# A change to a kernel

A Trainium2 kernel in raw Bass. Each change is traced through the code before it is run; then its result is given, and at the end why.

## The inputs

From the reference program:

~~~python
D_MODEL = 1024
BATCH = 1
SEQ = 512
DEPTH = 1
DEC_BATCH = 8
DEC_SEQ = 4
PAST_LEN = 4096
PAGE_SIZE = 128
D_RNN = D_MODEL
N_LRU_BLOCKS = 16
LRU_BLOCK = D_RNN // N_LRU_BLOCKS
LRU_CONV_W = 4
LRU_C = 8.0
D_CONV = D_MODEL
CONF_CONV_W = 31
N_EXPERTS = 16
N_GROUPS = 4
EXPERTS_PER_GROUP = N_EXPERTS // N_GROUPS
TOP_K = 2
D_EXPERT = D_MODEL // 2
N_IN = 2 * D_RNN + 2 * D_CONV + 2 * D_MODEL
SPLITS = [D_RNN, 2 * D_RNN, 2 * D_RNN + D_CONV, 2 * D_RNN + 2 * D_CONV, 2 * D_RNN + 2 * D_CONV + D_MODEL]
RMS_EPS = 1e-6
LN_EPS = 1e-5
kernel_name = 'hawk_conformer_moe_adaln_step'
~~~

The reference program's inputs, by name, type and shape:

~~~text
x_prompt: float32 [1, 512, 1024]
x_sample: float32 [8, 4, 1024]
state_lru_h: float32 [1, 8, 1024]
state_lru_conv: float32 [1, 8, 3, 1024]
state_conf_conv: float32 [1, 8, 30, 1024]
c_prompt: float32 [1, 1024]
c_sample: float32 [8, 1024]
w_ada: float32 [1, 1024, 6144]
b_ada: float32 [1, 6144]
g_mix: float32 [1, 1024]
g_ffn: float32 [1, 1024]
w_in: float32 [1, 1024, 6144]
b_in: float32 [1, 6144]
lru_conv_w: float32 [1, 4, 1024]
lru_conv_b: float32 [1, 1024]
lru_wa: float32 [1, 16, 64, 64]
lru_ba: float32 [1, 1024]
lru_wx: float32 [1, 16, 64, 64]
lru_bx: float32 [1, 1024]
lru_lambda: float32 [1, 1024]
w_lru_o: float32 [1, 1024, 1024]
conf_conv_w: float32 [1, 31, 1024]
conf_conv_b: float32 [1, 1024]
conf_ln_g: float32 [1, 1024]
conf_ln_b: float32 [1, 1024]
w_conf_o: float32 [1, 1024, 1024]
w_out: float32 [1, 1024, 1024]
w_router: float32 [1024, 16]
b_router: float32 [16]
w_gate: float32 [1, 16, 1024, 512]
w_up: float32 [1, 16, 1024, 512]
w_down: float32 [1, 16, 512, 1024]
g_final: float32 [1024]
~~~

## The kernel

This version passes the check below. Parts that the changes do not touch are left out, as marked.

~~~python
from contextlib import ExitStack
import concourse.bass as bass
from concourse import mybir
F32 = mybir.dt.float32
F32R = mybir.dt.float32r
BF16 = mybir.dt.bfloat16
I32 = mybir.dt.int32
ALU = mybir.AluOpType
ACT = mybir.ActivationFunctionType
AX = mybir.AxisListType.X
P = 128
D = 1024
KC = D // P
TP = 512
NS, TS = 8, 4
TSAMP = NS * TS
T = TP + TSAMP
HALF = T // 2
NSEQ = 1 + NS
TILES = [P, P, P, P, TSAMP]
NT = len(TILES)
GC = 4
GW = GC * P
CT = 32
W3, W30 = 3, 30
NE, NG, EG = 16, 4, 4
DE = D // 2
CAP = P
MORE = (T - 1) // P
AHEAD = 3
EMPTY = 8
# ... lines 32 to 34 left out
MAX_OVER = 2 * T * 4 // (4 * P + 1)
# ... lines 36 to 38 left out
R_CB, R_LNG, R_LNB, R_BA, R_BX, R_LAM, R_GMIX, R_LB, R_BIN = 67, 68, 69, 70, 71, 72, 73, 74, 75
# ... lines 40 to 46 left out
def build(nc, a):
    stream = weight_stream()
    split_no, split_at = {}, []
    for n, (kind, g, c) in enumerate(stream):
        if kind in ("in", "lo"):
# ... lines 52 to 54 left out
    PIECE = KC * HW
    with ExitStack() as ctx:
        def sb(name, shape, dt=F32):
            return ctx.enter_context(nc.sbuf_tensor(name, shape, dt))
        def sem(name):
            return ctx.enter_context(nc.semaphore(name))
# ... lines 61 to 67 left out
        ring_a = sb("ring_a", [P, 6 * PIECE])
# ... lines 69 to 79 left out
        region_b = sb("region_b", [P, 12288])
# ... lines 81 to 91 left out
        def carve(region, at, dims):
            n = 1
            for d in dims:
                n *= d
            v = region[:, at:at + n]
            if len(dims) == 2:
                return v.rearrange("p (a b) -> p a b", a=dims[0])
            if len(dims) == 3:
                return v.rearrange("p (a b c) -> p a b c", a=dims[0], b=dims[1])
            return v
# ... lines 102 to 124 left out
        x1 = carve(region_b, 4352, (NT, D))
# ... lines 126 to 140 left out
        yb = carve(region_d, 4 * D, (2, D))
# ... lines 142 to 145 left out
        bg = [carve(region_e, m * T, (T,)) for m in range(GC - 1)] + [carve(region_d, 6528, (T,))]
        u_s = region_e[:, 1728:2176].rearrange("p (k s t) -> p k s t", k=KC, s=NS)
# ... lines 148 to 154 stand in the diff
        slot = [slot_a[:, :, :]] + [slot_c[:, i] for i in range(SLOTS - 1)]
        wg = carve(ring_a, 0, (KC, DE))
        wu = carve(ring_a, 4096, (KC, DE))
        wd = carve(ring_a, 8192, (DE // P, D))
# ... lines 159 to 175 left out
        eps_ln = sb("eps_ln", [P, 1])
        hst = sb("hst", [P, 2, GC * NS])
# ... lines 178 to 184 stand in the diff
        wr = sb("wr", [P, KC, NE])
        br = sb("br", [P, NE])
        zero_row = region_e[:, 0:D]
        iota_tmp = region_d[:, 8192:8192 + P].bitcast(I32)
# ... lines 189 to 195 stand in the diff
        rs = sb("rs", [P, 12, NT])
        gsb = region_b[:, 2 * D + 640:2 * D + 740].rearrange("p (j t g) -> p j t g", j=5, t=NT)
# ... lines 198 to 206 stand in the diff
        idx_ov = sb("idx_ov", [P, 1], I32)
        cnt = sb("cnt", [P, NE])
        ovf = region_b[:, 3 * D:3 * D + NE * MORE].rearrange("p (e j) -> p e j", j=MORE)
        ovr = region_b[:, 3 * D + 64:3 * D + 64 + 3 * NE * MORE].rearrange("p (a c) -> p a c", a=3)
        ovi = sb("ovi", [P, NE * MORE])
        ovm = [x.rearrange("p (k c) -> p k c", k=MAX_OVER) for x in
               (region_b[:, 11520:11520 + MAX_OVER * NE * MORE], region_c[:, 12288:12288 + MAX_OVER * NE * MORE])]
        ovk = sb("ovk", [P, MAX_OVER])
        ovt_f = sb("ovt_f", [P, 3, MAX_OVER])
        ovt = sb("ovt", [P, 1 + MAX_OVER], I32)
# ... lines 217 to 243 left out
        ssq_clear = sem("ssq_clear")
# ... lines 245 to 251 stand in the diff
        pool_step = sem("pool_step")
# ... lines 253 to 316 left out
        idx_ps = sem("idx_ps")
        idx_ok = sem("idx_ok")
# ... lines 319 to 332 left out
        y_act = sem("y_act")
# ... lines 334 to 346 stand in the diff
        outs_done = sem("outs_done")
# ... lines 348 to 353 left out
        piece_of = {key_n: n for n, key_n in enumerate(stream)}
# ... lines 355 to 387 left out
        def last_use(n):
            kind, g, c = stream[n]
# ... lines 390 to 407 left out
        class Chain:
            def __init__(self, eng, s):
                self.eng, self.s, self.n = eng, s, 0
            def do(self, ins):
                ins.then_inc(self.s, 1)
                self.n += 1
                return ins
            def wait(self):
                self.eng.wait_ge(self.s, self.n)
            def wait_but_one(self):
                self.eng.wait_ge(self.s, self.n - 1)
            def link(self, ins):
                self.do(ins)
                self.wait()
# ... lines 422 to 424 left out
        def _(sp):
            sp.dma_start(crow[0:1, :], a["c_prompt"]).then_inc(crow_in, 16)
            sp.dma_start(crow[1:NSEQ, :], a["c_sample"]).then_inc(crow_in, 16)
            def load(n):
                kind, g, c = stream[n]
# ... lines 430 to 458 left out
            for t in range(NT):
                sp.dma_start(xt[0:TILES[t], t, :], x_rows(t)).then_inc(x_in, 16)
# ... lines 461 to 475 left out
            sp.dma_start(br[:, :], a["b_router"].rearrange("(o n) -> o n", o=1).to_broadcast([P, NE]))\
              .then_inc(bd_in, 16)
# ... lines 478 to 485 stand in the diff
            load(2)
# ... lines 487 to 507 left out
            def spread(dst, j, done):
                src = mod_scr[:, j * D:(j + 1) * D]
                sp.dma_start(dst[:, 0, :], src[0:1, :].to_broadcast([P, D])).then_inc(done, 16)
# ... lines 511 to 526 left out
            for t in range(NT):
                sp.dma_start(x1[0:TILES[t], t, :], x_rows(t)).then_inc(x1_in, 16)
            sp.wait_ge(merged_ok, KC)
            spread(gt2_bc, 5, bc2_in)
            sp.dma_start(gffn_bc, a["g_ffn"].to_broadcast([P, D])).then_inc(bc2_in, 16)
# ... lines 532 to 552 left out
            n_over = sp.value_load(ovt[0:1, MAX_OVER:MAX_OVER + 1], min_val=0, max_val=MAX_OVER)
            with sp.If(n_over > 0):
                with sp.Fori(0, n_over) as k:
                    e = sp.value_load(ovt[0:1, bass.ds(k, 1)], min_val=0, max_val=NE - 1)
                    sp.wait_ge(ov_key, k + 1)
                    for w, src in ((wg, a["w_gate"]), (wu, a["w_up"])):
                        sp.dma_start(w, src[0, bass.ds(e, 1)].rearrange("e (p k) n -> p (e k) n", p=P))\
                          .then_inc(ov_w, 16)
                    sp.dma_start(wd, a["w_down"][0, bass.ds(e, 1)].rearrange("e (k p) n -> p (e k) n", p=P))\
# ... lines 562 to 567 stand in the diff
                sp.dma_start(dst, yo[0:TILES[t], t % 2, :]).then_inc(y_out[t % 2], 16)
            sp.wait_ge(y_out[0], 16 * 3)
# ... lines 570 to 574 left out
        def _(pool):
# ... lines 576 to 579 left out
            ch.wait()
            g.affine_select(out=ident[:, :], in_=ident[:, :], compare_op=ALU.not_equal, fill=1.0,
                            base=0, pattern=[[-1, P]], channel_multiplier=1).then_inc(consts, 1)
            g.affine_select(out=tri[:, :], in_=tri[:, :], compare_op=ALU.is_ge, fill=1.0,
                            base=0, pattern=[[-1, P]], channel_multiplier=1).then_inc(consts, 1)
# ... lines 585 to 589 left out
            g.memset(zero_row, 0.0).then_inc(zero_ok, 1)
            def table(dst, pattern, n, cm=0, base=0):
                r = dst.shape[0]
                ch.link(g.iota(iota_tmp[0:r, 0:n], pattern=pattern, base=base, channel_multiplier=cm))
                ch.link(g.tensor_copy(dst, iota_tmp[0:r, 0:n]))
# ... lines 595 to 601 stand in the diff
            table(ovi[:, :], [[1, NE * MORE]], NE * MORE)
            table(ovk[:, :], [[1, MAX_OVER]], MAX_OVER)
            table(ov4[:, :], [[MORE, NE]], NE)
# ... lines 605 to 635 left out
            pool.wait_ge(y_clear, 16)
# ... lines 637 to 682 left out
            def gather(e, s):
                g.indirect_dma_start(out=xg[s], out_offset=None, in_=hf_scr,
                                     in_offset=bass.IndirectOffsetOnAxis(ap=idx_i[:, e:e + 1], axis=0),
# ... lines 686 to 693 stand in the diff
                        pool.wait_ge(xgt_ps, e - XGS + 1)
                    pool.wait_ge(idx_ok, e + 1)
                    gather(e, e % XGS)
                if e >= XGS:
                    pool.wait_ge(y_act, e - XGS + 1)
                    store(e - XGS, (e - XGS) % 2)
            pool.wait_ge(y_store[0], 16 * (NE // 2))
            pool.wait_ge(y_store[1], 16 * (NE // 2))
            pool.wait_ge(ov_ok, 1)
            n_over = pool.value_load(ovt[0:1, MAX_OVER:MAX_OVER + 1], min_val=0, max_val=MAX_OVER)
            with pool.If(n_over > 0):
                with pool.Fori(0, n_over) as k:
                    pool.wait_ge(ov_idx, k + 1)
                    g.tensor_tensor(idx_vg[:, :], idx_vf[:, :], ovk[:, 0:1], ALU.add)
                    pool.drain()
                    g.tensor_copy(idx_ov[:, :], idx_vg[:, :])
                    pool.drain()
                    g.indirect_dma_start(out=xg[0], out_offset=None, in_=hf_scr,
                                         in_offset=bass.IndirectOffsetOnAxis(ap=idx_ov[:, :], axis=0),
# ... lines 713 to 729 stand in the diff
            ch = Chain(act, act_step)
            act.wait_ge(crow_in, 32)
            s_.activation(crow[0:NSEQ, :], crow[0:NSEQ, :], ACT.Silu).then_inc(csilu, 1)
# ... lines 733 to 735 left out
            for t in range(NT):
                n = TILES[t]
                s_.activation(junk1[0:n, :], xt[0:n, t, :], ACT.Square, accum_out=ssq[0:n, t:t + 1]).then_inc(ssq_ok, 1)
# ... lines 739 to 741 left out
            s_.activation(spt[:, 1, :], spt[:, 0, :], ACT.Exp, scale=-1.0).then_inc(sp_exp, 1)
            act.wait_ge(rms_ask, 1)
            s_.activation(nt1[:, :], ssq[:, :], ACT.Sqrt).then_inc(rms_sqrt, 1)
            act.wait_ge(rstd_ok, 1)
            for t in range(NT):
                n = TILES[t]
                s_.activation(xt[0:n, t, :], xt[0:n, t, :], ACT.Copy, scale=rstd[0:n, t:t + 1]).then_inc(xn_ok, 1)
            def split_hi(q):
# ... lines 750 to 755 left out
                s_.activation(w_hi[:, q % 2], raw[n % 2], ACT.Copy).then_inc(w_hi_ok, 1)
            split_hi(0)
            act.wait_ge(modt_ok, 1)
            def hm_first(t):
# ... lines 760 to 762 left out
                s_.activation(hm_hi[:, :, ts], hm[:, :, ts], ACT.Copy).then_inc(hm_hi_ok, 1)
# ... lines 764 to 774 left out
            def drain(n):
                kind, g, m = work[n]
                act.wait_ge(pairs, n + 1)
                if kind == "in":
                    k = (g % 2) * GC + m
                    bias = rt[:, k, R_BIN + g // 2:R_BIN + g // 2 + 1]
                    if g in (G_CA, G_CA + 1):
                        ins = s_.activation(two(glu[:, k, W30:]), pair(n), ACT.Identity, bias=bias)
                    elif g in (G_CB, G_CB + 1):
                        if k >= 2:
                            act.wait_ge(conv_ok, k - 1)
                        ins = s_.activation(two(sg[:, k % 2, :]), pair(n), ACT.Sigmoid, bias=bias)
                    elif g in (G_U, G_U + 1):
                        ins = s_.activation(two(u[:, k, W3:]), pair(n), ACT.Identity, bias=bias)
                    elif g in (G_GATE, G_GATE + 1):
                        ins = s_.activation(two(z[:, k, :]), pair(n), ACT.Gelu_apprx_tanh, bias=bias)
                    else:
                        if m == 0 and g == G_BL + 1:
                            act.wait_ge(merged_ok, GC)
                        elif m == 0 and g != G_BC:
                            act.wait_ge(pair_dve, GC if g == G_BC + 1 else 2 * GC)
                        ins = s_.activation(two(bg[m]), pair(n), ACT.Sigmoid, bias=bias)
                elif kind == "r":
                    k = g * GC + m
                    act.wait_ge(last_tr, 1)
                    ins = s_.activation(two(tt[:, m, :]), pair(n), ACT.Sigmoid, bias=rt[:, k, R_BA:R_BA + 1])
                elif kind == "i":
                    k = g * GC + m
                    ins = s_.activation(two(ii[:, m, :]), pair(n), ACT.Sigmoid, bias=rt[:, k, R_BX:R_BX + 1])
                elif kind == "mean":
                    ins = s_.activation(two(ln_mean), pair(n), ACT.Copy, scale=1.0 / D)
                elif kind == "var":
                    ins = s_.activation(two(ln_rstd), pair(n), ACT.Sqrt, bias=eps_ln[:, :], scale=1.0 / D)
                ins.then_inc(pair_act, 1)
            def squares():
                act.wait_ge(cent_ok, 1)
                for k in range(KC):
                    if k >= 2:
                        act.wait_ge(sq_used, k - 1)
                    s_.activation(ln_sq[:, k % 2, :], dc[:, k, :], ACT.Square).then_inc(sq_ok, 1)
            def first_taps(k):
# ... lines 816 to 820 left out
                ins = s_.activation(dc[:, k, 0:TP], glu[:, k, 0:TP], ACT.Identity, bias=rt[:, k, R_CB:R_CB + 1],
                                    scale=taps[:, 0:1])
# ... lines 823 to 826 left out
            def root(g):
                act.wait_ge(t_copied, g + 1)
                s_.activation(tt, tt, ACT.Sqrt).then_inc(sqrt_ok, 1)
            act.wait_ge(consts, 4)
            for n in range(len(work)):
# ... lines 832 to 837 left out
                kind, g, m = work[n]
# ... lines 839 to 842 left out
                if (kind, g, m) == ("in", G_BC, 2):
                    act.wait_ge(ln_ok, 1)
                    for k in range(KC):
                        s_.activation(dc[:, k, :], dc[:, k, :], ACT.Silu, bias=rt[:, k, R_LNB:R_LNB + 1],
                                      scale=rt[:, k, R_LNG:R_LNG + 1]).then_inc(sn_ok, 1)
                drain(n)
# ... lines 849 to 853 left out
                if n in ada_after:
# ... lines 855 to 857 left out
                    s_.activation(ada_tmp[:, j % 2, :], ps[:, 6, :], ACT.Copy).then_inc(ada_cp, 1)
# ... lines 859 to 862 left out
                if (kind, g, m) == ("in", G_BL, 1):
                    act.wait_ge(pairs, place[("co", 1, GC - 1)] + 1)
                    for h in range(2):
                        act.wait_ge(z_ok, h + 1)
                        hs = slice(h * GC, (h + 1) * GC)
                        s_.activation(z_hi[:, hs], z[:, hs], ACT.Copy).then_inc(z_hi_ok, 1)
                if kind == "i" and m == GC - 1:
                    act.wait_ge(sp_ok, 1)
                    act.wait_ge(pair_act, sum(by_act[:n + 1]))
                    for c in range(GC):
                        ins = s_.activation(tt[:, c, :], tt[:, c, :], ACT.Tanh,
                                            scale=sp4[:, g * GC + c:g * GC + c + 1])
# ... lines 875 to 877 left out
            def unit_high(n):
# ... lines 879 to 883 left out
                s_.activation(hi_slot(n), raw_slot(n), ACT.Copy).then_inc(unit_hi, 1)
            def hft_half(t):
# ... lines 886 to 889 left out
                s_.activation(hft[:, t % 2, 4:KC, 0:n],
                              ps[:, 5, :].rearrange("p (k c) -> p k c", k=4)[:, :, 0:n], ACT.Copy).then_inc(hft_act, 1)
            for t in range(NT):
# ... lines 893 to 896 left out
                s_.activation(yb[0:n, 1, :], x1[0:n, t, :], ACT.Square, accum_out=ssq[0:n, t:t + 1]).then_inc(ssq_ok, 1)
# ... lines 898 to 900 left out
                s_.activation(nt1[0:n, t:t + 1], ssq[0:n, t:t + 1], ACT.Sqrt).then_inc(rms_sqrt, 1)
# ... lines 902 to 907 left out
            s_.activation(lg, lg, ACT.Exp).then_inc(exp_ok, 1)
            def rows_high(e):
                act.wait_ge(xgt_ps, e + 1)
                s_.activation(xgt_hi[:, :, :], ps[:, 2:4, :].rearrange("p b (k c) -> p (b k) c", k=4), ACT.Copy)\
                  .then_inc(xgt_act, 1)
            def silu(e):
                act.wait_ge(unit_used, unit_no[("gate", e, 1)] + 1)
                s_.activation(act_g, ps[:, 0, :], ACT.Silu).then_inc(silu_ok, 1)
            def y_rows(e):
                s = e % 2
# ... lines 918 to 924 stand in the diff
                  .then_inc(ht_ok, 1)
# ... lines 926 to 948 left out
            n_over = act.value_load(ovt[0:1, MAX_OVER:MAX_OVER + 1], min_val=0, max_val=MAX_OVER)
            with act.If(n_over > 0):
                with act.Fori(0, n_over) as k:
                    act.wait_ge(ov_pe, k * 5 + 3)
# ... lines 953 to 968 stand in the diff
                s_.activation(junk[0:n, :], x1[0:n, t, :], ACT.Square, accum_out=ssq[0:n, t:t + 1]).then_inc(fin_act, 1)
                act.wait_ge(rms_ask, NT + t + 2)
                s_.activation(nt1[0:n, t:t + 1], ssq[0:n, t:t + 1], ACT.Sqrt).then_inc(rms_sqrt, 1)
        @block.tensor
        def _(pe):
            mm, tr = nc.tensor.matmul, nc.tensor.transpose
# ... lines 975 to 1004 left out
            def ada_add(j):
# ... lines 1006 to 1013 left out
                mm(out, sel[:, :], ada_tmp[:, j % 2, :], start=(j < 4), stop=True).then_inc(ada_sum, 1)
# ... lines 1015 to 1171 left out
            for t in range(NT + 1):
                for q in range(min(t, NT - 1) + 1):
                    last = q == min(t, NT - 1)
# ... lines 1175 to 1189 stand in the diff
                    ins = tr(ps[:, 2 + k // 4, (k % 4) * P:(k % 4 + 1) * P], xg[e % XGS][:, k * P:(k + 1) * P], ident[:, :])
                ins.then_inc(xgt_ps, 1)
            def gate_up(e):
                pe.wait_ge(xgt_act, e + 1)
                pe.wait_ge(xgt_dve, e + 1)
                for b, kind in enumerate(("gate", "up")):
                    for c in range(2):
                        n = unit_no[(kind, e, c)]
# ... lines 1198 to 1211 left out
            def down(e):
                pe.wait_ge(ht_lo_ok, e + 1)
                if e:
                    pe.wait_ge(y_act, e)
                for c in range(2):
# ... lines 1217 to 1220 left out
                    for k in range(2):
                        for x, w in ((act_hi, w_h), (act_lo, w_h), (act_hi, w_l)):
                            for h in range(2):
                                ins = mm(ps[:, 5 + h, :], x[:, 2 * c + k, :], w[:, k, h * DE:(h + 1) * DE],
# ... lines 1225 to 1228 left out
            for e in range(NE):
                gate_up(e)
                if e < NE - 1:
                    xg_turn(e + 1)
                if e + AHEAD < NE:
                    index(e + AHEAD, (e + AHEAD) % 2)
                if e:
                    down(e - 1)
                h_turn(e)
            down(NE - 1)
            pe.wait_ge(ov_ok, 1)
            n_over = pe.value_load(ovt[0:1, MAX_OVER:MAX_OVER + 1], min_val=0, max_val=MAX_OVER)
            with pe.If(n_over > 0):
# ... lines 1242 to 1248 stand in the diff
                        ins = tr(ps[:, 2 + c // 4, (c % 4) * P:(c % 4 + 1) * P], xg[0][:, c * P:(c + 1) * P], ident[:, :])
                    ins.then_inc(ov_pe, 1)
                    pe.wait_ge(ov_dve, k * 4 + 1)
                    pe.wait_ge(ov_w, k * 48 + 48)
                    for w, b in ((wg, 0), (wu, 1)):
                        for c in range(KC):
                            ins = mm(ps[:, b, :], xgt[:, c, :], w[:, c, :], start=(c == 0), stop=(c == KC - 1))
                    ins.then_inc(ov_pe, 1)
                    pe.wait_ge(ov_dve, k * 4 + 2)
# ... lines 1258 to 1260 left out
                    pe.wait_ge(ov_dve, k * 4 + 3)
# ... lines 1262 to 1269 left out
        def _(dve):
# ... lines 1271 to 1283 left out
            ch.wait()
# ... lines 1285 to 1291 left out
            def ada_rows(j):
                dst = mod1[0:NSEQ, j * GW:(j + 1) * GW]
                dve.wait_ge(ada_sum, j + 1)
                dve.wait_ge(bias_in, 16)
                v.tensor_tensor(dst, ps[0:NSEQ, 2 + j % 2, :], dst, ALU.add).then_inc(ada_ok, 1)
# ... lines 1297 to 1356 left out
            ch.wait()
# ... lines 1358 to 1366 left out
            def conformer(k):
# ... lines 1368 to 1382 left out
                ch.wait()
# ... lines 1384 to 1386 left out
                v.tensor_reduce(out, prod, AX, ALU.add).then_inc(prod_used, 1)
# ... lines 1388 to 1407 left out
            def lru_1(g):
# ... lines 1409 to 1413 left out
                v.reciprocal(rec, rec).then_inc(t_copied, 1)
# ... lines 1415 to 1425 left out
            def lru_4(g):
                def step(x, s):
                    return x[:, :, TP:].rearrange("p m (s t) -> p m s t", s=NS)[:, :, :, s]
# ... lines 1429 to 1438 left out
            def last_rows(i, n, bank_rows):
                dve.wait_ge(last_tr, i + 1)
                dst = (last_glu, last_u, last_h)[i]
# ... lines 1442 to 1454 left out
            v.tensor_tensor(dc, dc, ln_mean.unsqueeze(1).to_broadcast([P, KC, T]), ALU.subtract).then_inc(cent_ok, 1)
# ... lines 1456 to 1459 left out
            v.tensor_tensor(dc, dc, ln_rstd.unsqueeze(1).to_broadcast([P, KC, T]), ALU.mult).then_inc(ln_ok, 1)
# ... lines 1461 to 1494 left out
            for h in range(2):
                dve.wait_ge(z_hi_ok, h + 1)
                hs = slice(h * GC, (h + 1) * GC)
                v.tensor_tensor(z_lo[:, hs], z[:, hs], z_hi[:, hs].bitcast(F32), ALU.subtract).then_inc(z_lo_ok, 1)
# ... lines 1499 to 1506 left out
            def unit_low(n):
                dve.wait_ge(unit_hi, n + 1)
                v.tensor_tensor(lo_slot(n), raw_slot(n), hi_slot(n).bitcast(F32), ALU.subtract).then_inc(unit_lo, 1)
# ... lines 1510 to 1571 left out
            ch.wait()
            def c16(x):
                return x.unsqueeze(2).to_broadcast([P, NT, NE])
            def row16(x):
                return x[:, :].unsqueeze(1).to_broadcast([P, NT, NE])
            r = [rs[:, j, :] for j in range(12)]
            ch.link(v.tensor_reduce(r[0], lg, AX, ALU.max))
            v.tensor_tensor(lg, lg, c16(r[0]), ALU.subtract).then_inc(exp_ask, 1)
# ... lines 1580 to 1602 left out
            for best, idx, oh in ((r[3], r[4], oh1), (r[5], r[6], oh2)):
                ch.link(v.tensor_reduce(best, pr, AX, ALU.max))
                ch.link(v.tensor_tensor(r6, pr, c16(best), ALU.is_lt))
                ch.link(v.scalar_tensor_tensor(r6, r6, 100.0, row16(iota_e), ALU.mult, ALU.add))
                ch.link(v.tensor_reduce(idx, r6, AX, ALU.min))
                ch.link(v.tensor_tensor(oh, row16(iota_e), c16(idx), ALU.is_equal))
                ch.link(v.scalar_tensor_tensor(pr, oh, -10.0, pr, ALU.mult, ALU.add))
# ... lines 1610 to 1619 stand in the diff
            ch.link(v.tensor_tensor(key, rank, selb[:, :, :], ALU.mult))
            ch.link(v.tensor_scalar(r7, selb[:, :, :], 10000.0, -10000.0, ALU.mult, ALU.add))
            ch.link(v.tensor_tensor(key, key, r7, ALU.add))
            def row_masks(e, s):
# ... lines 1624 to 1640 stand in the diff
                                xgt_hi[:, :, :].bitcast(F32), ALU.subtract).then_inc(xgt_dve, 1)
            def hidden(e):
# ... lines 1643 to 1645 left out
            def hidden_low(e):
                dve.wait_ge(ht_ok, e + 1)
                v.tensor_tensor(act_lo[:, :, :], ps[:, 4, :].rearrange("p (k c) -> p k c", k=DE // P),
                                act_hi[:, :, :].bitcast(F32), ALU.subtract).then_inc(ht_lo_ok, 1)
# ... lines 1650 to 1655 left out
            def step(e):
                next_low()
                next_low()
                next_low()
                hidden(e)
                if e < NE - 1:
# ... lines 1662 to 1668 stand in the diff
                    row_masks(e + AHEAD + 1, e % 2)
                hidden_low(e)
                if e:
                    next_low()
# ... lines 1673 to 1679 stand in the diff
            ch.wait()
            flags = ovf[:, :, :].rearrange("p e j -> p (e j)")
            ch.link(v.memset(ovr[:, 0, :], 1.0))
            ch.link(v.tensor_tensor_scan(ovr[:, 1, :], ovr[:, 0, :], flags, 0.0, ALU.mult, ALU.add))
# ... lines 1684 to 1689 stand in the diff
            ch.link(v.tensor_tensor(ovm[1], ovm[0], ovi[:, :].unsqueeze(1).to_broadcast(big), ALU.mult))
            code, first, exp_ = (ovt_f[:, j, :] for j in range(3))
            ch.link(v.tensor_reduce(code, ovm[1], AX, ALU.add))
            ch.link(v.tensor_tensor(ovm[1][:, :, 0:NE], code.unsqueeze(2).to_broadcast(small),
                                    ov4[:, :].unsqueeze(1).to_broadcast(small), ALU.is_ge))
            ch.link(v.tensor_reduce(exp_, ovm[1][:, :, 0:NE], AX, ALU.add))
            ch.link(v.tensor_scalar(exp_, exp_, -1.0, None, ALU.add))
# ... lines 1697 to 1721 stand in the diff
            with dve.If(n_over > 0):
                with dve.Fori(0, n_over) as k:
# ... lines 1724 to 1738 stand in the diff
                    dve.wait_ge(ov_act, k + 1)
                    v.tensor_tensor(act_g, act_g, ps[:, 1, :], ALU.mult).then_inc(ov_dve, 1)
# ... lines 1741 to 1763 stand in the diff
                    ch.do(v.reciprocal(r_, q_))
                ch.wait()
                if t < NT:
                    v.tensor_tensor(xr, xr, y1, ALU.add).then_inc(fin_dve, 1)
# ... lines 1768 to 1796 left out
~~~

## The check

Each version is built for the chip and then run in the instruction-level simulator with its race detector on. The run must end, and the outputs must be finite and agree with the reference within bounds. A version can fail by a data race, a semaphore race, a deadlock, NaN or inf, wrong values, a read of memory that it has not written, or a refusal by the build. The simulator fills memory that was never written with NaN and refuses most reads of bytes that still belong to an earlier tile.

## Change 1, to the kernel above

~~~diff
--- before.py
+++ after.py
@@ -148,7 +148,6 @@
         gffn_bc = carve(region_e, 0, (D,))
         gfin_bc = carve(region_e, D, (D,))
         ya = carve(ring_a, 0, (NT, D))
-        yc = carve(ring_a, NT * D, (NT, D))
         yo = carve(region_c, 0, (2, D))
         junk = carve(region_c, 2 * D, (D,))
         unit_raw = [carve(ring_a, s * UNIT, (UNIT,)) for s in range(RAWS)]
@@ -178,7 +177,6 @@
         iota_e = sb("iota_e", [P, NE])
         grp_e = sb("grp_e", [P, NE])
         iota_g = sb("iota_g", [P, NG])
-        base_e = sb("base_e", [P, NE])
         slot_row = sb("slot_row", [P, P], BF16)
         tokid = sb("tokid", [P, NT, 2], BF16)
         valid = sb("valid", [P, NT])
@@ -189,7 +187,7 @@
         ps = ctx.enter_context(nc.psum_tensor("ps", [P, 8, 512], F32))
         mod_scr = nc.dram_tensor("mod_scr", (NSEQ, 6 * D), F32, kind="Internal").ap()
         hf_scr = nc.dram_tensor("hf_scr", (T, D), F32, kind="Internal").ap()
-        y_scr = nc.dram_tensor("y_scr", ((NE + MAX_OVER) * CAP, D), F32, kind="Internal").ap()
+        acc_scr = nc.dram_tensor("acc_scr", (T + CAP, D), F32, kind="Internal").ap()
         rb = region_b[:, 2 * D:2 * D + 8 * NT * NE].rearrange("p (j t e) -> p j t e", j=8, t=NT)
         lg, pr, m16, oh1, oh2, key, r6, r7 = (rb[:, j] for j in range(8))
         rank = lg
@@ -198,9 +196,14 @@
         sel_b = region_b[:, 2 * D + 820:2 * D + 860].bitcast(BF16).rearrange("p (t e) -> p t e", t=NT)
         selb = region_b[:, 2 * D + 740:2 * D + 820].rearrange("p (t e) -> p t e", t=NT)
         w12 = sb("w12", [P, 2, NT])
-        slot_i = sb("slot_i", [P, 2, NT], I32)
+        tok6 = region_b[:, 3 * D + 256:3 * D + 256 + NT * NE * 3].bitcast(BF16)\
+            .rearrange("p (t e c) -> p t e c", t=NT, e=NE)
+        tok_ov = region_b[:, 3 * D + 512:3 * D + 512 + NT * 3].bitcast(BF16).rearrange("p (t c) -> p t c", t=NT)
+        w_slot = sb("w_slot", [P, NE + 1])
+        spare = sb("spare", [P, 1])
         mb = region_b[:, 0:NT * P].bitcast(BF16).rearrange("p (s t r) -> p s t r", s=2, t=NT)
-        idx_f = sb("idx_f", [P, 2, 2])
+        idx_f = sb("idx_f", [P, 2])
+        idx_t = sb("idx_t", [P, 1])
         idx_i = sb("idx_i", [P, NE], I32)
         idx_vf = sb("idx_vf", [P, 1])
         idx_vg = sb("idx_vg", [P, 1])
@@ -245,7 +248,10 @@
         x1_half = sem("x1_half")
         idx_cp = sem("idx_cp")
         ov_key = sem("ov_key")
-        slot_ok = sem("slot_ok")
+        tok_ok = sem("tok_ok")
+        wt_ok = sem("wt_ok")
+        wt_ps = sem("wt_ps")
+        w_slot_ok = sem("w_slot_ok")
         y_clear = sem("y_clear")
         zero_ok = sem("zero_ok")
         consts = sem("consts")
@@ -334,13 +340,14 @@
         y_store = [sem(f"y_store{s}") for s in range(2)]
         ov_w = sem("ov_w")
         ov_idx = sem("ov_idx")
+        ov_t = sem("ov_t")
         ov_x = sem("ov_x")
         ov_pe = sem("ov_pe")
         ov_dve = sem("ov_dve")
         ov_act = sem("ov_act")
         ov_st = sem("ov_st")
+        ov_done = sem("ov_done")
         y_in = [sem(f"y_in{t}") for t in range(NT)]
-        y_scaled = sem("y_scaled")
         fin_dve = sem("fin_dve")
         fin_act = sem("fin_act")
         fin_ok = sem("fin_ok")
@@ -478,8 +485,8 @@
             sp.dma_start(a["ccs"][0, :, 0:W30 - TS, :], a["state_conf_conv"][0, :, TS:W30, :])\
               .then_inc(outs_done, 16)
             sp.wait_ge(zero_ok, 1)
-            sp.dma_start(y_scr[NE * CAP:, :].rearrange("(t p) d -> p t d", p=CAP),
-                         zero_row[0:CAP, :].unsqueeze(1).to_broadcast([CAP, MAX_OVER, D])).then_inc(y_clear, 16)
+            sp.dma_start(acc_scr.rearrange("(t p) d -> p t d", p=96),
+                         zero_row[0:96, :].unsqueeze(1).to_broadcast([96, (T + CAP) // 96, D])).then_inc(y_clear, 16)
             sp.wait_ge(x_tr, NT)
             sp.wait_ge(modt_tr, 1)
             sp.dma_start(mod2[0:1, :], a["b_ada"][:, 4 * GW:]).then_inc(bias2_in, 16)
@@ -562,6 +569,9 @@
                       .then_inc(ov_w, 16)
             with sp.Else():
                 sp.nop()
+            sp.wait_ge(ov_done, 1)
+            for t in range(NT):
+                sp.dma_start(ya[0:TILES[t], t, :], acc_scr[t * P:t * P + TILES[t], :]).then_inc(y_in[t], 16)
             for t in range(NT):
                 sp.wait_ge(fin_ok, t + 1)
                 dst = a["yp"][0, t * P:(t + 1) * P, :] if t < NT - 1 else a["ys"].rearrange("s t d -> (s t) d")
@@ -595,7 +605,7 @@
             table(iota_e[:, :], [[1, NE]], NE)
             table(grp_e[:, :], [[1, NG], [0, EG]], NE)
             table(iota_g[:, :], [[1, NG]], NG)
-            table(base_e[:, :], [[CAP, NE]], NE)
+            table(spare[:, :], [[0, 1]], 1, cm=1, base=T)
             table(slot_row[:, :], [[1, P]], P)
             table(tokid[:, :, 0], [[0, NT]], NT, cm=1, base=-EMPTY)
             table(tokid[:, :, 1], [[1, NT]], NT, base=-EMPTY)
@@ -686,8 +696,12 @@
                                      bounds_check=T - 1, oob_is_err=False)\
                  .then_inc(xg_full[s], 16)
             def store(e, s):
-                g.dma_start(y_scr[e * CAP:(e + 1) * CAP, :], yb[0:CAP, s, :]).then_inc(y_store[s], 16)
+                if e:
+                    pool.wait_ge(y_store[1 - s], 16 * ((e + 1) // 2))
+                g.indirect_dma_start(out=acc_scr, out_offset=bass.IndirectOffsetOnAxis(ap=idx_i[:, e:e + 1], axis=0),
+                                     in_=yb[0:CAP, s, :], in_offset=None, compute_op=ALU.add).then_inc(y_store[s], 16)
             pool.wait_ge(lg_ps, NT)
+            g.tensor_copy(tok6[:, :, :, 0:2], tokid[:, :, :].unsqueeze(2).to_broadcast([P, NT, NE, 2])).then_inc(tok_ok, 1)
             for e in range(NE + XGS):
                 if e < NE:
                     if e >= XGS:
@@ -713,17 +727,14 @@
                                          bounds_check=T - 1, oob_is_err=False)\
                      .then_inc(ov_x, 16)
                     pool.wait_ge(ov_dve, k * 4 + 4)
-                    g.dma_start(y_scr[bass.ds((k + NE) * CAP, CAP), :], yb[0:CAP, 0, :]).then_inc(ov_st, 16)
+                    g.tensor_tensor(idx_vg[:, :], idx_vf[:, :], ovk[:, 0:1], ALU.add)
+                    pool.drain()
+                    g.indirect_dma_start(out=acc_scr, out_offset=bass.IndirectOffsetOnAxis(ap=idx_ov[:, :], axis=0),
+                                         in_=yb[0:CAP, 0, :], in_offset=None, compute_op=ALU.add).then_inc(ov_st, 16)
                     pool.wait_ge(ov_st, k * 16 + 16)
             with pool.Else():
                 pool.nop()
-            pool.wait_ge(slot_ok, 2)
-            for t in range(NT):
-                n = TILES[t]
-                for j, dst in enumerate((ya, yc)):
-                    g.indirect_dma_start(out=dst[0:n, t, :], out_offset=None, in_=y_scr,
-                                         in_offset=bass.IndirectOffsetOnAxis(ap=slot_i[0:n, j, t:t + 1], axis=0))\
-                     .then_inc(y_in[t], 16)
+            g.memset(idx_vg[:, :], 0.0).then_inc(ov_done, 1)
         @block.scalar
         def _(act):
             s_ = nc.scalar
@@ -918,7 +929,9 @@
                 act.wait_ge(unit_used, unit_no[("down", e, 1)] + 1)
                 if e >= 2:
                     act.wait_ge(y_store[s], 16 * (e // 2))
-                s_.activation(yb[:, s, :].rearrange("p (h n) -> p h n", h=2), ps[:, 5:7, :], ACT.Copy).then_inc(y_act, 1)
+                act.wait_ge(w_slot_ok, e + 1)
+                s_.activation(yb[:, s, :].rearrange("p (h n) -> p h n", h=2), ps[:, 5:7, :], ACT.Copy,
+                              scale=w_slot[:, e:e + 1]).then_inc(y_act, 1)
             def hidden_high(e):
                 act.wait_ge(ht_ps, e + 1)
                 s_.activation(act_hi[:, :, :], ps[:, 4, :].rearrange("p (k c) -> p k c", k=DE // P), ACT.Copy)\
@@ -953,16 +966,8 @@
                     s_.activation(act_g, ps[:, 0, :], ACT.Silu).then_inc(ov_act, 1)
             with act.Else():
                 act.nop()
-            def scale_first(t):
-                n = TILES[t]
-                act.wait_ge(y_in[t], 32)
-                s_.activation(ya[0:n, t, :], ya[0:n, t, :], ACT.Copy, scale=w12[0:n, 0, t:t + 1]).then_inc(y_scaled, 1)
-            act.wait_ge(slot_ok, 2)
-            scale_first(0)
             for t in range(NT):
                 n = TILES[t]
-                if t < NT - 1:
-                    scale_first(t + 1)
                 act.wait_ge(fin_dve, t + 1)
                 if t:
                     act.wait_ge(fin_act, t)
@@ -1175,15 +1180,25 @@
                     w = tri if last and t < NT else ones_b
                     ins = mm(ps[:, 7, t * NE:(t + 1) * NE], w[:, :], sel_b[:, q, :], start=(q == 0), stop=last)
             ins.then_inc(rank_ps, 1)
-            def index(e, s, first=False):
+            def index(e, s):
                 pe.wait_ge(mb_ok, e + 1)
-                if not first:
-                    pe.wait_ge(idx_cp, e)
+                if e:
+                    pe.wait_ge(w_slot_ok, e)
+                c = 2 if e == 0 else 5
                 for t in range(NT):
-                    ins = mm(ps[:, 7, 256 + 2 * s:258 + 2 * s], mb[:, s, t, :], tokid[:, t, :], start=(t == 0), stop=(t == NT - 1))
+                    ins = mm(ps[:, 7, 256:256 + c], mb[:, s, t, :], tok6[:, t, e, 0:c], start=(t == 0), stop=(t == NT - 1))
                 ins.then_inc(idx_ps, 1)
-            for e in range(AHEAD):
-                index(e, e % 2, first=(e == 0))
+            def weigh_first():
+                pe.wait_ge(idx_cp, 1)
+                pe.wait_ge(wt_ok, 1)
+                for t in range(NT):
+                    ins = mm(ps[:, 7, 258:261], mb[:, 0, t, :], tok6[:, t, 0, 2:5], start=(t == 0), stop=(t == NT - 1))
+                ins.then_inc(wt_ps, 1)
+            pe.wait_ge(tok_ok, 1)
+            index(0, 0)
+            weigh_first()
+            index(1, 1)
+            index(2, 0)
             def xg_turn(e):
                 pe.wait_ge(xg_full[e % XGS], 16 * (e // XGS + 1))
                 for k in range(KC):
@@ -1242,7 +1257,7 @@
                 with pe.Fori(0, n_over) as k:
                     pe.wait_ge(mb_ok, k + NE + 1)
                     for t in range(NT):
-                        ins = mm(ps[:, 7, 0:2], mb[:, 0, t, :], tokid[:, t, :], start=(t == 0), stop=(t == NT - 1))
+                        ins = mm(ps[:, 7, 0:5], mb[:, 0, t, :], tok_ov[:, t, 0:5], start=(t == 0), stop=(t == NT - 1))
                     ins.then_inc(ov_pe, 1)
                     pe.wait_ge(ov_x, k * 16 + 16)
                     for c in range(KC):
@@ -1610,10 +1625,6 @@
             ch.link(v.tensor_tensor(selb[:, :, :], oh1, oh2, ALU.add))
             ch.link(v.tensor_tensor(selb[:, :, :], selb[:, :, :], c16(valid[:, :]), ALU.mult))
             v.tensor_copy(sel_b, selb[:, :, :]).then_inc(sel_ok, 1)
-            ch.link(v.tensor_tensor(r[7], r[3], r[5], ALU.add))
-            ch.link(v.reciprocal(r[7], r[7]))
-            ch.do(v.tensor_tensor(w12[:, 0, :], r[3], r[7], ALU.mult))
-            ch.do(v.tensor_tensor(w12[:, 1, :], r[5], r[7], ALU.mult))
             dve.wait_ge(rank_ps, 1)
             ch.do(v.tensor_copy(cnt[:, :], ps[:, 7, NT * NE:(NT + 1) * NE]))
             ch.link(v.tensor_copy(rank, ps[:, 7, 0:NT * NE].rearrange("p (t e) -> p t e", t=NT)))
@@ -1624,17 +1635,39 @@
                 for t in range(NT):
                     ins = v.tensor_scalar(mb[:, s, t, :], slot_row[:, :], key[:, t, bass.ds(e, 1)], None, ALU.is_equal)
                 ins.then_inc(mb_ok, 1)
-            def row_index(e, s):
+            def row_weight(e):
+                v.tensor_reduce(w_slot[:, e:e + 1], ps[:, 7, 258:261], AX, ALU.add).then_inc(w_slot_ok, 1)
+            def row_index(e):
                 dve.wait_ge(idx_ps, e + 1)
-                v.tensor_scalar(idx_f[:, s, :], ps[:, 7, 256 + 2 * s:258 + 2 * s], float(EMPTY), None, ALU.add)\
-                 .then_inc(idx_cp, 1)
+                v.tensor_scalar(idx_f[:, :], ps[:, 7, 256:258], float(EMPTY), None, ALU.add).then_inc(idx_cp, 1)
+                if e:
+                    row_weight(e)
                 dve.wait_ge(idx_cp, e + 1)
-                v.scalar_tensor_tensor(idx_i[:, bass.ds(e, 1)], idx_f[:, s, 1:2], float(P), idx_f[:, s, 0:1],
-                                       ALU.mult, ALU.add).then_inc(idx_ok, 1)
+                ch.link(v.scalar_tensor_tensor(idx_t[:, :], idx_f[:, 1:2], float(P), idx_f[:, 0:1], ALU.mult, ALU.add))
+                v.tensor_scalar(idx_i[:, e:e + 1], idx_t[:, :], spare[:, 0:1], None, ALU.min).then_inc(idx_ok, 1)
+            def token_weights():
+                ch.link(v.tensor_tensor(r[7], r[3], r[5], ALU.add))
+                ch.link(v.reciprocal(r[7], r[7]))
+                ch.do(v.tensor_tensor(w12[:, 0, :], r[3], r[7], ALU.mult))
+                ch.link(v.tensor_tensor(w12[:, 1, :], r[5], r[7], ALU.mult))
+                ch.do(v.tensor_tensor(r6, oh1, c16(w12[:, 0, :]), ALU.mult))
+                ch.link(v.tensor_tensor(r7, oh2, c16(w12[:, 1, :]), ALU.mult))
+                ch.link(v.tensor_tensor(r6, r6, r7, ALU.add))
+                dve.wait_ge(tok_ok, 1)
+                for c in range(2):
+                    ch.link(v.tensor_copy(tok6[:, :, :, 2 + c], r6))
+                    ch.link(v.tensor_tensor(r6, r6, tok6[:, :, :, 2 + c], ALU.subtract))
+                v.tensor_copy(tok6[:, :, :, 4], r6).then_inc(wt_ok, 1)
             row_masks(0, 0)
-            for e in range(AHEAD):
-                row_masks(e + 1, 1 - e % 2)
-                row_index(e, e % 2)
+            row_index(0)
+            row_masks(1, 1)
+            token_weights()
+            dve.wait_ge(wt_ps, 1)
+            row_weight(0)
+            row_masks(2, 0)
+            row_index(1)
+            row_masks(3, 1)
+            row_index(2)
             def rows_low(e):
                 dve.wait_ge(xgt_act, e + 1)
                 v.tensor_tensor(xgt_lo[:, :, :], ps[:, 2:4, :].rearrange("p b (k c) -> p (b k) c", k=4),
@@ -1662,7 +1695,7 @@
                     rows_low(e + 1)
                 next_low()
                 if e + AHEAD < NE:
-                    row_index(e + AHEAD, (e + AHEAD) % 2)
+                    row_index(e + AHEAD)
                 if e:
                     next_low()
                 if e + AHEAD + 1 < NE:
@@ -1673,7 +1706,7 @@
             next_low()
             next_low()
             rows_low(0)
-            for e in range(3):
+            for e in range(4):
                 step(e)
             for j in range(MORE):
                 ch.do(v.tensor_scalar(ovf[:, :, j], cnt[:, :], float(CAP * (j + 1)), None, ALU.is_gt))
@@ -1684,6 +1717,8 @@
             ch.link(v.tensor_copy(ovt[:, MAX_OVER:MAX_OVER + 1], ovr[:, 1, NE * MORE - 1:NE * MORE]))
             ch.link(v.tensor_tensor(ovr[:, 0, :], ovr[:, 1, :], flags, ALU.mult))
             ch.link(v.tensor_scalar(ovr[:, 0, :], ovr[:, 0, :], -1.0, None, ALU.add))
+            for e in range(4, 6):
+                step(e)
             big, small = [P, MAX_OVER, NE * MORE], [P, MAX_OVER, NE]
             ch.link(v.tensor_tensor(ovm[0], ovr[:, 0, :].unsqueeze(1).to_broadcast(big),
                                     ovk[:, :].unsqueeze(2).to_broadcast(big), ALU.is_equal))
@@ -1697,25 +1732,7 @@
             ch.link(v.scalar_tensor_tensor(first, exp_, -float(MORE), code, ALU.mult, ALU.add))
             ch.link(v.tensor_scalar(first, first, float(CAP), float(CAP), ALU.mult, ALU.add))
             v.tensor_copy(ovt[:, 0:MAX_OVER], exp_).then_inc(ov_ok, 1)
-            start, step_ = ovr[:, 1, :].rearrange("p (e j) -> p e j", j=MORE), ovr[:, 2, :].rearrange("p (e j) -> p e j", j=MORE)
-            ch.link(v.tensor_scalar(ovr[:, 1, :], ovr[:, 1, :], float(CAP), float(CAP * (NE - 1)), ALU.mult, ALU.add))
-            for j in range(MORE):
-                ch.do(v.tensor_scalar(start[:, :, j], start[:, :, j], -float(CAP * (j + 1)), None, ALU.add))
-            ch.wait()
-            ch.do(v.tensor_tensor(step_[:, :, 0], start[:, :, 0], base_e[:, :], ALU.subtract))
-            for j in range(1, MORE):
-                ch.do(v.tensor_tensor(step_[:, :, j], start[:, :, j], start[:, :, j - 1], ALU.subtract))
-            ch.link(v.tensor_tensor(r6, rank, row16(base_e), ALU.add))
-            for j in range(MORE):
-                ch.link(v.tensor_scalar(r7, rank, float(CAP * (j + 1)), None, ALU.is_ge))
-                ch.link(v.tensor_tensor(r7, r7, step_[:, :, j].unsqueeze(1).to_broadcast([P, NT, NE]), ALU.mult))
-                ch.link(v.tensor_tensor(r6, r6, r7, ALU.add))
-            for j, oh in enumerate((oh1, oh2)):
-                ch.link(v.tensor_tensor(r7, oh, r6, ALU.mult))
-                ch.link(v.tensor_reduce(r[8], r7, AX, ALU.add))
-                v.tensor_copy(slot_i[:, j, :], r[8]).then_inc(slot_ok, 1)
-                dve.wait_ge(slot_ok, j + 1)
-            for e in range(3, NE):
+            for e in range(6, NE):
                 step(e)
             dve.wait_ge(ov_ok, 1)
             n_over = dve.value_load(ovt[0:1, MAX_OVER:MAX_OVER + 1], min_val=0, max_val=MAX_OVER)
@@ -1724,15 +1741,19 @@
                     e = dve.value_load(ovt[0:1, bass.ds(k, 1)], min_val=0, max_val=NE - 1)
                     v.tensor_scalar(ovkey[:, :], key[:, :, bass.ds(e, 1)].rearrange("p t o -> p (t o)"),
                                     ovt_f[:, 1, bass.ds(k, 1)], None, ALU.subtract).then_inc(ov_key, 1)
+                    v.tensor_copy(tok_ov[:, :, :], tok6[:, :, bass.ds(e, 1), :].rearrange("p t o c -> p t (o c)"))
                     dve.wait_ge(ov_key, k + 1)
                     for t in range(NT):
                         ins = v.tensor_scalar(mb[:, 0, t, :], slot_row[:, :], ovkey[:, t:t + 1], None, ALU.is_equal)
                     ins.then_inc(mb_ok, 1)
                     dve.wait_ge(ov_pe, k * 5 + 1)
-                    v.tensor_scalar(idx_f[:, 0, :], ps[:, 7, 0:2], float(EMPTY), None, ALU.add).then_inc(idx_cp, 1)
+                    v.tensor_scalar(idx_f[:, :], ps[:, 7, 0:2], float(EMPTY), None, ALU.add).then_inc(idx_cp, 1)
+                    v.tensor_reduce(w_slot[:, NE:NE + 1], ps[:, 7, 2:5], AX, ALU.add).then_inc(w_slot_ok, 1)
                     dve.wait_ge(idx_cp, k + NE + 1)
-                    v.scalar_tensor_tensor(idx_vf[:, :], idx_f[:, 0, 1:2], float(P), idx_f[:, 0, 0:1],
-                                           ALU.mult, ALU.add).then_inc(ov_idx, 1)
+                    v.scalar_tensor_tensor(idx_t[:, :], idx_f[:, 1:2], float(P), idx_f[:, 0:1],
+                                           ALU.mult, ALU.add).then_inc(ov_t, 1)
+                    dve.wait_ge(ov_t, k + 1)
+                    v.tensor_scalar(idx_vf[:, :], idx_t[:, :], spare[:, 0:1], None, ALU.min).then_inc(ov_idx, 1)
                     dve.wait_ge(ov_pe, k * 5 + 2)
                     v.tensor_copy(xgt[:, :, :], ps[:, 2:4, :].rearrange("p b (k c) -> p (b k) c", k=4)).then_inc(ov_dve, 1)
                     dve.wait_ge(ov_pe, k * 5 + 3)
@@ -1741,23 +1762,22 @@
                     dve.wait_ge(ov_pe, k * 5 + 4)
                     v.tensor_copy(act_t, ps[:, 4, :].rearrange("p (k c) -> p k c", k=DE // P)).then_inc(ov_dve, 1)
                     dve.wait_ge(ov_pe, k * 5 + 5)
-                    v.tensor_copy(yb[:, 0, :].rearrange("p (h n) -> p h n", h=2), ps[:, 5:7, :]).then_inc(ov_dve, 1)
+                    dve.wait_ge(w_slot_ok, k + NE + 1)
+                    v.tensor_scalar(yb[:, 0, :].rearrange("p (h n) -> p h n", h=2), ps[:, 5:7, :],
+                                    w_slot[:, NE:NE + 1], None, ALU.mult).then_inc(ov_dve, 1)
             with dve.Else():
                 dve.nop()
             for t in range(NT + 1):
                 if t < NT:
                     n = TILES[t]
-                    y1, y2_, xr = ya[0:n, t, :], yc[0:n, t, :], x1[0:n, t, :]
-                    dve.wait_ge(y_in[t], 32)
-                    dve.wait_ge(y_scaled, t + 1)
-                    ch.do(v.scalar_tensor_tensor(y1, y2_, w12[0:n, 1, t:t + 1], y1, ALU.mult, ALU.add))
+                    y1, xr = ya[0:n, t, :], x1[0:n, t, :]
+                    dve.wait_ge(y_in[t], 16)
                 if t:
                     n_ = TILES[t - 1]
                     r_, q_, w_ = (x[0:n_, t - 1:t] for x in (rstd, nt1, ssq))
                     dve.wait_ge(fin_act, t)
                     v.tensor_scalar(w_, w_, 1.0 / D, RMS_EPS, ALU.mult, ALU.add).then_inc(rms_ask, 1)
                 if t < NT:
-                    ch.wait()
                     ch.do(v.tensor_tensor(y1, y1, gt2_bc[0:n, t // 4, :], ALU.mult))
                 if t:
                     dve.wait_ge(rms_sqrt, NT + t + 1)
~~~

### Trace

1. The diff in order.
- `yc`, `base_e`, `slot_i`, `slot_ok`, `y_scaled` go.
- `y_scr` becomes `acc_scr` of (T + CAP, D) rows.
- New: `tok6`, `tok_ov` (region_b), `w_slot`, `spare`, `idx_t`, a single `idx_f`, and semaphores `tok_ok`, `wt_ok`, `wt_ps`, `w_slot_ok`, `ov_t`, `ov_done`.
- SP: clears `acc_scr`; after `ov_done` loads `ya`.
- Pool: `spare` table, accumulating scatter in `store` and overflow, `tok6` columns 0:2, `ov_done` memset.
- ACT: `y_rows` scales by `w_slot`; the `scale_first` calls go.
- PE: `index` writes bank 7 columns 256:261; `weigh_first`; overflow uses `tok_ov`.
- DVE: `row_weight`, `token_weights`, new `row_index`, step ranges 4/6/NE, slot arithmetic removed, final add simplified.

2. Sizes. T = 544, NT = 5, MORE = 4, MAX_OVER = 4352 // 513 = 8. `acc_scr` has 672 rows = 7 × 96, so the clear covers all of it. `tok6` takes 240 floats from 3328 to 3568, which is 480 bf16 = 5·16·6. `ovr` ends at 3072 + 64 + 192 = 3328. `tok_ov` is 3584 to 3599 and `x1` starts at 4352, so the printed carves do not overlap. Other region_b names in unprinted lines cannot be checked.

3. Indices. An occupied slot gives p + 128t < 544, below `spare` = 544 + p, so `min` keeps it. An empty slot sums to zero; adding EMPTY gives (8, 8), or 1032, and `min` gives 544 + p. The largest is 671, inside 672 rows. Are indices repeated in one scatter? The Trainium skill's DMA page says duplicates lose additions; here tokens are unique per expert and spare rows differ per partition. The gather still skips values above T − 1.

4. Scatter order. The same page says an accumulate must wait for the earlier one. e=1 waits `y_store[0]` ≥ 16, e=2 waits `y_store[1]` ≥ 16, e=3 waits `y_store[0]` ≥ 32, e=15 waits `y_store[0]` ≥ 128. Each names full completion of the preceding store, and only one increment stream is open. The first follows `pool.wait_ge(y_clear, 16)`. Overflow starts after both counts reach 128. The accumulate is issued from Pool, which is the permitted generator.

5. First index trips. Pool fills columns 0:2 after `lg_ps`, then `tok_ok`. PE `index(0)` writes 256:258 and reads only columns 0:2 while DVE may fill 2, 3 and 4: disjoint bytes. `weigh_first` waits `idx_cp` 1, so the DVE read of bank 7 is over, and `wt_ok` 1. DVE reads 258:261 only after `wt_ps` 1, giving `w_slot_ok` 1. `index(1)` waits `w_slot_ok` 1, `index(2)` waits 2. `row_masks(2, 0)` overwrites `mb[0]` after `wt_ps`, when its second reader is done. No cycle: DVE supplies `idx_cp` and `wt_ok` before waiting `wt_ps`.

6. Middle and last trips. Step 5 calls `row_index(8)`, which waits `idx_ps` 9, then `row_masks(9, 1)`; `mb[1]` was last read by `index(7)`. PE `index(8)` waits `w_slot_ok` 8. `index(15)` waits 15, supplied by `row_index(14)`. Its zero region in bank 7 holds no open group. `w_slot_ok` ends at 16; ACT's e + 1 waits reach 16. The single `idx_f` is safe since `ch.link` finishes its reader before the next trip, and its write is awaited through `idx_cp`.

7. Weights. Could partitions 32 to 127 of tile 4 poison the matmul? `w12` was formerly used only for `0:n`, whereas `tok6` is now read on all 128 partitions; zero times NaN would be NaN. The initialisation of `lg` is in unprinted lines. The printed `Exp`, reductions and one-hots run over full tiles, and finite stale input stays finite after max subtraction. `mb` is zero there because `key` is −10000. No printed line shows a NaN, but the point does not close fully.

8. `token_weights` chain. `w12` columns are both awaited before `r6` and `r7`; the three bf16 parts are stored with links between copy and subtraction. `row_weight` sums three columns, so weights retain nearly fp32 precision. `r6` and `r7` were last needed for `key`, linked earlier. Column 5 of `tok6` has no writer and is copied to `tok_ov` in overflow, though PE reads `0:5` only; what region_b held there is not printed.

9. Overflow, k = 0 then 1. DVE copies `tok_ov` before the `mb_ok` increment in the same queue, and PE waits for it. The new Pool line rereads `idx_vf` after `ov_dve` 4k + 4. Can DVE overwrite it meanwhile? At k + 1 DVE waits `ov_pe` 5(k+1) + 1, for which PE needs only `mb_ok`; no Pool completion intervenes before the `idx_vf` write. That is an unordered read and write when `n_over` ≥ 2. The value in `idx_vg` is then discarded, since the scatter uses `idx_ov`. With 1088 assignments over 16 experts (68 on average against CAP 128), the path need not run at all; the input routing is not printed.

10. Tail. The memset increments `ov_done` after all `y_store` and `ov_st` waits, so SP reads completed sums. `ya` overlaps `unit_raw` and `wg`; their readers precede the last `y_act` or `ov_dve`, hence `ov_done`. `y_in[t]` receives one DMA of 16 and DVE waits 16. The gt2 product is chained and `ch.wait()` still precedes the add to `xr`. The removed `slot_ok` waits guarded only removed gathers and scales.

11. Split steps. `cnt`, `ovf` and `ovr[:, 0]` stay live across steps 4 and 5, and no printed line of `step` writes them. The ranges 0..3, 4..5, 6..15 cover every expert once.

12. Weighing. The main path closes. The riskiest new access there is the repeated accumulation into `acc_scr`, closed by `pool.wait_ge(y_store[1 - s], 16 * ((e + 1) // 2))`. The remaining danger is the `idx_vf` reread, which needs at least two overflow blocks; behind it stand the unprinted inactive rows of `lg` and, in overflow, column 5 of `tok6`. A pass is the likelier forecast, with a data race as the leading alternative.

Verdict before the run: it passes the check (chance of passing: 70 in 100).

### Result

The version passed the check. It also gave the right result on a Trainium2 chip.

## Why change 1 passed

A near version failed with a data race:

~~~text
PsumBankConflict: PSUM bank conflict (core 0): DVE READ(ps) and the earlier PE WRITE(ps) both use PSUM bank 7, partitions 0-31, and nothing orders them: the earlier instruction is PE instruction #3308 and engine DVE is only synchronized with PE instructions through #3303.
Prior Instruction I-5505 :  PE Matmult out=[dt.float32@ps_set+3908:[[4096, 128], [1, 3]]] in=[dt.bfloat16@region_b_set+7048:[[24576, 128], [1, 3]], dt.bfloat16@region_b_set+1152:[[24576, 128], [1, 128]]] start_tensor_calc=False stop_tensor_calc=True tile_size=(128, 128) tile_position=(0, 0)  update:S[wt_ps]++1
[cut]
~~~

From that version to this one (the hunks that bear on the fault; 7 others are left out):

~~~diff
--- before.py
+++ after.py
@@ -1173,27 +1181,23 @@
                     ins = mm(ps[:, 7, t * NE:(t + 1) * NE], w[:, :], sel_b[:, q, :], start=(q == 0), stop=last)
             ins.then_inc(rank_ps, 1)
-            def index(e, s, first=False):
+            def index(e, s):
                 pe.wait_ge(mb_ok, e + 1)
-                if not first:
-                    pe.wait_ge(idx_cp, e)
+                if e:
+                    pe.wait_ge(w_slot_ok, e)
+                c = 2 if e == 0 else 5
                 for t in range(NT):
-                    ins = mm(ps[:, 7, 256 + 2 * s:258 + 2 * s], mb[:, s, t, :], tok6[:, t, e, 0:2],
-                             start=(t == 0), stop=(t == NT - 1))
+                    ins = mm(ps[:, 7, 256:256 + c], mb[:, s, t, :], tok6[:, t, e, 0:c], start=(t == 0), stop=(t == NT - 1))
                 ins.then_inc(idx_ps, 1)
-            def weigh(e, s):
+            def weigh_first():
+                pe.wait_ge(idx_cp, 1)
                 pe.wait_ge(wt_ok, 1)
-                if e >= 2:
-                    pe.wait_ge(w_slot_ok, e - 1)
                 for t in range(NT):
-                    ins = mm(ps[:, 7, 320 + 4 * s:323 + 4 * s], mb[:, s, t, :], tok6[:, t, e, 2:5],
-                             start=(t == 0), stop=(t == NT - 1))
+                    ins = mm(ps[:, 7, 258:261], mb[:, 0, t, :], tok6[:, t, 0, 2:5], start=(t == 0), stop=(t == NT - 1))
                 ins.then_inc(wt_ps, 1)
             pe.wait_ge(tok_ok, 1)
-            index(0, 0, first=True)
+            index(0, 0)
+            weigh_first()
             index(1, 1)
-            weigh(0, 0)
-            weigh(1, 1)
             index(2, 0)
-            weigh(2, 0)
             def xg_turn(e):
                 pe.wait_ge(xg_full[e % XGS], 16 * (e // XGS + 1))
@@ -1244,5 +1248,4 @@
                 if e + AHEAD < NE:
                     index(e + AHEAD, (e + AHEAD) % 2)
-                    weigh(e + AHEAD, (e + AHEAD) % 2)
                 if e:
                     down(e - 1)
@@ -1630,20 +1633,17 @@
             ch.link(v.tensor_tensor(key, key, r7, ALU.add))
             def row_masks(e, s):
-                if e >= 2:
-                    dve.wait_ge(wt_ps, e - 1)
                 for t in range(NT):
                     ins = v.tensor_scalar(mb[:, s, t, :], slot_row[:, :], key[:, t, bass.ds(e, 1)], None, ALU.is_equal)
                 ins.then_inc(mb_ok, 1)
-            def row_index(e, s):
+            def row_weight(e):
+                v.tensor_reduce(w_slot[:, e:e + 1], ps[:, 7, 258:261], AX, ALU.add).then_inc(w_slot_ok, 1)
+            def row_index(e):
                 dve.wait_ge(idx_ps, e + 1)
-                v.tensor_scalar(idx_f[:, s, :], ps[:, 7, 256 + 2 * s:258 + 2 * s], float(EMPTY), None, ALU.add)\
-                 .then_inc(idx_cp, 1)
+                v.tensor_scalar(idx_f[:, :], ps[:, 7, 256:258], float(EMPTY), None, ALU.add).then_inc(idx_cp, 1)
+                if e:
+                    row_weight(e)
                 dve.wait_ge(idx_cp, e + 1)
-                ch.link(v.scalar_tensor_tensor(idx_t[:, s:s + 1], idx_f[:, s, 1:2], float(P), idx_f[:, s, 0:1],
-                                               ALU.mult, ALU.add))
-                v.tensor_scalar(idx_i[:, e:e + 1], idx_t[:, s:s + 1], spare[:, 0:1], None, ALU.min).then_inc(idx_ok, 1)
-            def row_weight(e, s):
-                dve.wait_ge(wt_ps, e + 1)
-                v.tensor_reduce(w_slot[:, e:e + 1], ps[:, 7, 320 + 4 * s:323 + 4 * s], AX, ALU.add).then_inc(w_slot_ok, 1)
+                ch.link(v.scalar_tensor_tensor(idx_t[:, :], idx_f[:, 1:2], float(P), idx_f[:, 0:1], ALU.mult, ALU.add))
+                v.tensor_scalar(idx_i[:, e:e + 1], idx_t[:, :], spare[:, 0:1], None, ALU.min).then_inc(idx_ok, 1)
             def token_weights():
                 ch.link(v.tensor_tensor(r[7], r[3], r[5], ALU.add))
@@ -1660,13 +1660,13 @@
                 v.tensor_copy(tok6[:, :, :, 4], r6).then_inc(wt_ok, 1)
             row_masks(0, 0)
+            row_index(0)
             row_masks(1, 1)
-            row_index(0, 0)
             token_weights()
+            dve.wait_ge(wt_ps, 1)
+            row_weight(0)
             row_masks(2, 0)
-            row_index(1, 1)
-            row_weight(0, 0)
+            row_index(1)
             row_masks(3, 1)
-            row_index(2, 0)
-            row_weight(1, 1)
+            row_index(2)
             def rows_low(e):
                 dve.wait_ge(xgt_act, e + 1)
@@ -1696,9 +1696,7 @@
                 next_low()
                 if e + AHEAD < NE:
-                    row_index(e + AHEAD, (e + AHEAD) % 2)
+                    row_index(e + AHEAD)
                 if e:
                     next_low()
-                if e + AHEAD <= NE:
-                    row_weight(e + AHEAD - 1, (e + AHEAD - 1) % 2)
                 if e + AHEAD + 1 < NE:
                     row_masks(e + AHEAD + 1, e % 2)
~~~

The weak place is PSUM bank 7, where PE writes index and weight sums that DVE reads. The Trainium skill's PSUM page requires guarding by bank × quadrant, so disjoint columns do not help.

Here the bank changes hands strictly. `index(0)` raises `idx_ps`. DVE reads and raises `idx_cp`. `weigh_first` waits `idx_cp` 1, and `row_weight(0)` follows `wt_ps` 1. From then on, `pe.wait_ge(w_slot_ok, e)` holds `index(e)` until DVE's second read of trip e − 1. One group writes 256:261, so `idx_ps` covers both DVE reads.

The near version used separate weight columns. The message's PE write is at 3908 = 7 × 512 + 324, which is `320 + 4 * s` with s = 1. It is the last matmul of `weigh(1, 1)`, operand `tok6[:, 4, 1, 2:5]` (7048 = 6656 + 384 + 8).

DVE was ordered only through #3303. With five matmuls per group, that is the end of `weigh(0, 0)`, awaited as `wt_ps` 1 in `row_masks(2, 0)`. The DVE instruction is not named. It is likely the read in `row_index(1, 1)`, which waits only `idx_ps` 2 while `weigh(1, 1)` may run. The run showed that missing order, and the new waits remove it.

The trace in hindsight. Steps 5 and 6 decided it by following `idx_cp`, `wt_ps` and `w_slot_ok`; step 12 named the scatter as riskiest instead.

Step 5: "while DVE may fill 2, 3 and 4". DVE cannot do so during `index(0)`: `row_index(0)` waits `idx_ps` 1 before `token_weights` runs.

Step 8: "`r6` and `r7` were last needed for `key`". The `key` lines use `r7`; `r6` was last read in the top-k loop.

Step 10: the `slot_ok` waits "guarded only removed gathers and scales". A third, on DVE, followed the removed `slot_i` copy.

Step 11: "`cnt`, `ovf` and `ovr[:, 0]` stay live". Only `ovr[:, 0]` is read after steps 4 and 5.

Step 7 rested on left-out lines, and step 8 left column 5 open. The pass shows no NaN reached an output. Step 9's `idx_vf` reread still stands in the passing version, in the printed lines; two overflow blocks are not shown to have run.

To carry over. When a change adds a second matmul group to a PSUM bank that DVE reads, check that each read follows every group already issued to that bank and that each new group waits for the last read, whatever columns they use.
